# A change to a kernel

A Trainium2 kernel in raw Bass. Each change is traced through the code before it is run; then its result is given, and at the end why.

## The inputs

From the reference program:

~~~python
D_MODEL = 1024
BATCH = 1
SEQ = 256
DEPTH = 2
DEC_BATCH = 1
DEC_SEQ = 256
PAST_LEN = 128
HEAD_DIM = 64
N_Q_HEADS = 8
N_KV_HEADS = 2
Q_PER_KV = N_Q_HEADS // N_KV_HEADS
ATTN_WIDTH = N_Q_HEADS * HEAD_DIM
KV_WIDTH = N_KV_HEADS * HEAD_DIM
WINDOW = 128
ATTN_BLOCK = 128
KEY_SPAN = ATTN_BLOCK + 2 * WINDOW
ROPE_THETA = 10000.0
SSD_HEADS = 16
SSD_HEAD_DIM = 64
SSD_WIDTH = SSD_HEADS * SSD_HEAD_DIM
SSD_GROUPS = 2
SSD_HEADS_PER_GROUP = SSD_HEADS // SSD_GROUPS
SSD_STATE = 128
SSD_CONV = 5
SSD_CHUNK = 128
XBC_WIDTH = SSD_WIDTH + 2 * SSD_GROUPS * SSD_STATE
MIX_WIDTH = ATTN_WIDTH + SSD_WIDTH
IN_PROJ_WIDTH = ATTN_WIDTH + 2 * KV_WIDTH + SSD_WIDTH + XBC_WIDTH + 2 * SSD_HEADS
D_FF = 2816
FFN_CONV = 3
DEEPNORM_ALPHA = (2 * DEPTH) ** 0.25
DEEPNORM_BETA = (8 * DEPTH) ** -0.25
EPS = 1e-5
MASK_VALUE = -1e30
kernel_name = "hymba_style_bidir_ssd_swa_encoder"
_drawn_inputs = setup_inputs
def setup_inputs(seed: int = 0) -> dict:
    key = jax.random.key(seed)
    ks = jax.random.split(key, 24)
    f32 = jnp.float32
    nrm = lambda k, shape: jax.random.normal(k, shape, dtype=f32)
    dt0 = jnp.exp(jax.random.uniform(ks[9], (DEPTH, 2, SSD_HEADS), dtype=f32,
                                     minval=math.log(1e-3), maxval=math.log(1e-1)))
    return {
        "x_prompt": nrm(ks[0], (BATCH, SEQ, D_MODEL)),
        "x_sample": nrm(ks[1], (DEC_BATCH, DEC_SEQ, D_MODEL)),
        "ln_in_g": 1.0 + 0.02 * nrm(ks[2], (D_MODEL,)),
        "ln_in_b": 0.02 * nrm(ks[3], (D_MODEL,)),
        "w_in": nrm(ks[4], (DEPTH, D_MODEL, IN_PROJ_WIDTH)) * D_MODEL ** -0.5,
        "attn_sink": 0.5 * nrm(ks[5], (DEPTH, N_Q_HEADS)),
        "ssd_conv_w": nrm(ks[6], (DEPTH, SSD_CONV, XBC_WIDTH)) * SSD_CONV ** -0.5,
        "ssd_conv_b": 0.02 * nrm(ks[7], (DEPTH, XBC_WIDTH)),
        "ssd_a_log": jnp.log(jax.random.uniform(ks[8], (DEPTH, 2, SSD_HEADS), dtype=f32, minval=1.0, maxval=16.0)),
        "ssd_dt_bias": dt0 + jnp.log(-jnp.expm1(-dt0)),
        "ssd_d": 1.0 + 0.02 * nrm(ks[10], (DEPTH, SSD_HEADS)),
        "ssd_norm_g": 1.0 + 0.02 * nrm(ks[11], (DEPTH, SSD_WIDTH)),
        "w_out": nrm(ks[12], (DEPTH, MIX_WIDTH, D_MODEL)) * (MIX_WIDTH ** -0.5 * DEEPNORM_BETA),
        "ln1_g": 1.0 + 0.02 * nrm(ks[13], (DEPTH, D_MODEL)),
        "ln1_b": 0.02 * nrm(ks[14], (DEPTH, D_MODEL)),
        "w_up": nrm(ks[15], (DEPTH, D_MODEL, 2 * D_FF)) * D_MODEL ** -0.5,
        "ffn_conv_w": nrm(ks[16], (DEPTH, FFN_CONV, D_FF)) * FFN_CONV ** -0.5,
        "ffn_conv_b": 0.02 * nrm(ks[17], (DEPTH, D_FF)),
        "w_down": nrm(ks[18], (DEPTH, D_FF, D_MODEL)) * (D_FF ** -0.5 * DEEPNORM_BETA),
        "ln2_g": 1.0 + 0.02 * nrm(ks[19], (DEPTH, D_MODEL)),
        "ln2_b": 0.02 * nrm(ks[20], (DEPTH, D_MODEL)),
    }
def setup_inputs(seed=0):
    import zlib
    import numpy as np
    out = dict(_drawn_inputs(seed))
    spreads = {}
    factors = {'attn_sink': 8.0,
     'ssd_conv_b': 4.431,
     'ssd_d': 8.0,
     'ssd_norm_g': 6.741,
     'ffn_conv_b': 8.0}
    for name, (base, spread) in spreads.items():
        noise = np.random.default_rng([zlib.crc32(name.encode()), seed]).standard_normal(out[name].shape)
        drawn = base * np.exp(spread * noise) if base else spread * noise
        out[name] = __import__('jax').numpy.asarray(drawn.astype(out[name].dtype))
    for name, factor in factors.items():
        out[name] = (out[name] * factor).astype(out[name].dtype)
    return out
~~~

## The kernel

This version passes the check below. Parts that the changes do not touch are left out, as marked.

~~~python
from contextlib import ExitStack
import functools
import numpy as np
import concourse.bass as bass
from concourse import mybir
F32 = mybir.dt.float32
F32R = mybir.dt.float32r
ALU = mybir.AluOpType
ACT = mybir.ActivationFunctionType
AX_X = mybir.AxisListType.X
P = 128
DEPTH, D_MODEL, SEQ, NSEQ = 2, 1024, 256, 2
TOK = NSEQ * SEQ
BLK = 128
NBLK = TOK // BLK
HEAD = 64
QPK = 4
# ... lines 18 to 20 left out
CT = D_MODEL // P
# ... lines 22 to 25 left out
SCALE = HEAD ** -0.5
U_DT = 0
U_K, U_V, U_Q = 1, 2, 3
U_CONV = 7
N_CONV = 12
U_Z = U_CONV + N_CONV
U_OUT = 27
N_OUT = 12
U_UP = U_OUT + N_OUT
U_DOWN = U_UP + 2 * FT
UNITS = U_DOWN + FT
# ... lines 37 to 43 stand in the diff
PM = {}
PF = {}
def _columns(table, widths):
    at = 0
# ... lines 48 to 56 left out
CN_W = _columns(CN, [("ident", P), ("eps", 1), ("ln_g", CT), ("ln_b", CT), ("upper", P), ("lower", P), ("after", P),
                     ("before", P), ("cos", SEQ), ("sin", SEQ),
                     ("delta", HPG), ("neg_low", 1), ("is_a", 1), ("is_b", 1), ("a_of", 2), ("b_of", 2), ("cap_fwd", P), ("cap_bwd", P), ("fold", 32)])
PAIRS = [(g, t) for g in range(2) for t in range(NBLK)]
# ... lines 61 to 75 stand in the diff
        if U_Z <= n < U_OUT - 1:
            steps += [("SW", n - U_Z)]
        if 0 <= i < 8:
            steps += [("AS", i), ("AM", i)]
# ... lines 80 to 93 stand in the diff
            steps += [("DTT", 0), ("SX", 0), ("ROT", 4), ("SP", 0)]
        if n == 3:
            steps += [("SP2", 0)]
# ... lines 97 to 100 left out
        a = n - 19
        if a >= 1:
            steps += [("SF", a), ("SE", 3 * a + 2)]
# ... lines 104 to 111 stand in the diff
        if U_CONV <= n < U_Z:
            steps += [("F1", n), ("F2", n)]
        if 0 <= i < 8:
# ... lines 115 to 143 stand in the diff
                steps += [("SB", a + 1), ("SE", 3 * a + 3)]
            if a == 0:
                steps += [("SC", 1), ("SE", 4), ("SO", 0)]
            elif a < 7:
                steps += [("SO", a), ("SC", a + 1), ("SE", 3 * a + 4)]
# ... lines 149 to 179 left out
def trunk(nc, x_in, units, pm_d, pf_d, cn_d, gb_d, h_d, y_d):
    ctx = ExitStack()
    with ctx:
        def sb(name, shape, dt=F32):
            return ctx.enter_context(nc.sbuf_tensor(name, shape, dt))
# ... lines 185 to 193 left out
        KB = 1024
        ARENA_KB = 106
        arena_h = sb("arena_h", [P, CT * TOK])
        arena = sb("arena", [P, ARENA_KB * KB // 4])
        base_h = nc.sbuf_base - ARENA_KB * KB - CT * TOK * 4
        base = nc.sbuf_base - ARENA_KB * KB
        cn = sb("cn", [P, CN_W])
        avg = sb("avg", [P, P])
        avg_r = sb("avg_r", [P, P], F32R)
        st = sb("st", [P, NBLK, 4])
        moms = sb("moms", [P, NBLK, 2, 6])
        spare = sb("spare", [P, 1])
        pm = sb("pm", [P, PM_W])
        pf = sb("pf", [P, PF_W])
        dt = sb("dt", [P, NBLK, 32])
# ... lines 209 to 214 stand in the diff
        ha = at("ha", 0, [P, NBLK, D_MODEL])
        zs = at("zs", 0, [P, CT, TOK], start=base_h)
        bc = at("bc", 0, [P, 4, TOK])
        ropet = [at("ropet0", 0, [P, TOK]), at("ropet1", 2, [P, TOK])]
        own_w = at("own_w", 8, [P, 2, NBLK, P], F32R)
        off_w = at("off_w", 16, [P, 2, NBLK, P], F32R)
        qk = at("qk", 20, [P, 5, TOK])
        sqr = [at(f"sqr{n}", kb, [P, TOK]) for n, kb in enumerate((20, 22, 24, 26))]
        rms_sum = [at("rms_sum0", 28, [P, TOK]), at("rms_sum1", 30, [P, TOK])]
        rms_hi, rms_lo = at("rms_hi", 20, [P, TOK], F32R), at("rms_lo", 22, [P, TOK], F32R)
# ... lines 225 to 232 stand in the diff
        alo = at("alo", 66, [P, N_OUT, TOK], F32R)
        xs_tm = at("xs_tm", 50, [P, NBLK, SSD_WIDTH])
        cb = at("cb", 74, [P, 2, 8, P])
        x_d = [at("x_d0", 82, [P, 4, TOK]), at("x_d1", 0, [P, 4, TOK])]
        heads = [at(f"heads{t}", kb, [P, HPG, P], F32R) for t, kb in enumerate((20, 24, 34, 38))]
# ... lines 238 to 257 left out
        ps = ctx.enter_context(nc.psum_tensor("ps", [P, 8, 512], F32))
        def f(view):
            return view.bitcast(F32)
# ... lines 261 to 263 left out
        def pmc(name, lo=0, hi=None):
            a, b = PM[name]
            return pm[:, a + lo:(b if hi is None else a + hi)]
# ... lines 267 to 278 left out
        cum_done, own_done, off_done, heads_done = sem("cum_done"), sem("own_done"), sem("off_done"), sem("heads_done")
        ln_zeroed = sem("ln_zeroed")
        conv_center, conv_taps = sem("conv_center"), sem("conv_taps")
        conv_tanh, silu_done = sem("conv_tanh"), sem("silu_done")
        aux_full, t_evac, cb_done = sem("aux_full"), sem("t_evac"), sem("cb_done")
# ... lines 284 to 290 left out
        as_const, as_full, as_max = sem("as_const"), sem("as_full"), sem("as_max")
        as_exp, as_den, as_norm = sem("as_exp"), sem("as_den"), sem("as_norm")
        pt_done, ah_done, al_done = sem("pt_done"), sem("ah_done"), sem("al_done")
# ... lines 294 to 300 left out
        h_spilled, h_loaded, gb_loaded, affined = sem("h_spilled"), sem("h_loaded"), sem("gb_loaded"), sem("affined")
# ... lines 302 to 309 left out
        def take(use, free, counted, key, releases, counts=True):
# ... lines 311 to 315 left out
        for what, i in SCHED:
            aux = lambda key, rel, c=True: take(aux_use, aux_free, aux_counted, key, rel, c)
            if what == "DTT":
                aux(("DTT", 0), [(dtx_done, 1, 1)])
            elif what == "AA":
                aux(("AA", 0), [(own_split, 1, 1)])
            elif what == "AO":
                aux(("AO", 0), [(off_split, 2, 2)])
            elif what == "CB":
                aux(("CB", i), [(cb_done, 8, 2 * i + 2)])
            elif what == "T":
                n_t += 1
# ... lines 328 to 336 stand in the diff
                aux(("SD", i), [(y_sum, 8, i + 1)])
        AUX_N = len(aux_counted)
        def aux_bank(key):
            return 6 + aux_use[key] % 2
        def wait_aux_free(eng, L, key):
            n = aux_use[key] - 2
            if n >= 0:
                for s, per, count in aux_free[n]:
                    eng.wait_ge(s, L * per + count)
        def wait_aux_full(eng, L, key):
            eng.wait_ge(aux_full, L * AUX_N + aux_counted[key])
# ... lines 348 to 373 left out
        def transposed(s, c):
            return ps[:, TP_BANKS[s][c // 2], (c % 2) * SEQ:(c % 2 + 1) * SEQ]
        def pair_of(x, s, j):
            return x[:, 2 * j:2 * j + 2, token_cols(s)]
        def dt_raw(m):
            return raw[:, m % RING, 0:CT * 32].rearrange("p (c n) -> p c n", n=32)
        def dt_part(w, m, low):
# ... lines 381 to 386 stand in the diff
            which = "ln1" if idx % 2 else "ln2"
            (g0, g1), (b0, b1) = PF[which + "_g"], PF[which + "_b"]
            return pf[:, g0:g1], pf[:, b0:b1]
        block = ctx.enter_context(nc.Block())
        @block.sync
        def _(sp_eng):
            def load(m):
                if m >= RING:
                    sp_eng.wait_ge(unit_used, m - RING + 1)
                if m % UNITS == U_DT:
                    sp_eng.dma_start(raw[:, m % RING, 0:CT * 32], units[m][:, 0:CT * 32]).then_inc(raw_loaded[m % RING], 16)
                else:
                    sp_eng.dma_start(raw[:, m % RING, :], units[m]).then_inc(raw_loaded[m % RING], 16)
            def load_gb(idx):
                sp_eng.dma_start(gb[:], gb_d[idx].unsqueeze(0).broadcast_to((P, 2, D_MODEL))).then_inc(gb_loaded, 16)
            for t in range(2):
                sp_eng.dma_start(hb[:, t, :], x_in[t]).then_inc(x_loaded[t], 16)
            sp_eng.dma_start(cn[:, 0:CN_HEAD], cn_d[:, 0:CN_HEAD]).then_inc(cn_head, 16)
            load(0)
            load(1)
            for t in range(2, NBLK):
                sp_eng.dma_start(hb[:, t, :], x_in[t]).then_inc(x_loaded[t], 16)
            load(2)
            sp_eng.dma_start(cn[:, CN_HEAD:CN_W], cn_d[:, CN_HEAD:CN_W]).then_inc(cn_loaded, 16)
            for m in range(3, RING):
                load(m)
            for L in range(DEPTH):
                for n in range(UNITS):
                    if n == U_OUT + RING:
                        wait_aux_full(sp_eng, L, ("SD", 7))
                        load_gb(2 * L)
                        sp_eng.wait_ge(gated, L * 8 + 8)
                        sp_eng.wait_ge(seg_full, L * 8 + 8)
                        sp_eng.wait_ge(h_spilled, L * 16 + 16)
                        sp_eng.dma_start(ha[:], h_d).then_inc(h_loaded, 16)
                    if unit(L, n) >= RING:
                        load(unit(L, n))
                    if n == RING + 3:
                        sp_eng.wait_ge(ln_normed, L * 2 * NBLK + NBLK)
# ... lines 426 to 432 stand in the diff
                                                 v_tm[q * SQ:(q + 1) * SQ, :, :]).then_inc(v_spread, 16)
                    if n == U_DOWN + RING + 1:
                        wait_low(sp_eng, 2 * L + 1, 1, 1)
                        wait_low(sp_eng, 2 * L + 1, 1, 3)
                        load_gb(2 * L + 1)
            sp_eng.wait_ge(affined, (NORMS - 1) * 2 * NBLK)
            load_gb(NORMS - 1)
            for t in range(NBLK):
                for half in range(2):
                    cols = slice(half * 512, (half + 1) * 512)
                    sp_eng.wait_ge(y_ready, 2 * t + half + 1)
                    sp_eng.dma_start(y_d[t][:, cols], hb[:, t, cols]).then_inc(y_stored, 16)
            sp_eng.wait_ge(y_stored, NBLK * 2 * 16)
        @block.gpsimd
        def _(pool):
            def lows(idx):
                for s in range(NSEQ):
                    first = idx == 0 and s == 0
                    for j in () if idx == 0 and s else range(4) if first else (2, 3):
                        pool.wait_ge(ln_hi, (idx * NSEQ + s) * 4 + j + 1)
                        nc.gpsimd.tensor_tensor(pair_of(hlo, s, j), hfm[:, 2 * j:2 * j + 2, :], f(pair_of(hhi, s, j)),
                                                ALU.subtract).then_inc(entry_low if first else h_lows, 1)
            nc.gpsimd.memset(avg[:], 1.0 / D_MODEL).then_inc(avg_set, 1)
            for L in range(DEPTH):
# ... lines 457 to 470 left out
                for what, i in SCHED:
                    if what in ("S", "SH") and by_dma(unit(L, i - 1)):
                        m = unit(L, i - 1)
                        pool.wait_ge(low_minus, adds(m + 1))
                        pool.dma_start(wlo[:, m % RING, :], units[m], accum_op=ALU.add).then_inc(low_added[m % RING], 16)
                    elif what == "AN":
                        pool.wait_ge(as_den, L * 8 + i + 1)
                        for kt in range(2):
                            keys = sc[i % 2][:, :, kt * P:(kt + 1) * P]
                            nc.gpsimd.tensor_tensor(keys, keys, ast[:, i % 2, 5, :].unsqueeze(2).broadcast_to((P, QPK, P)),
                                                    ALU.mult).then_inc(as_norm, 1)
# ... lines 482 to 489 stand in the diff
                        pool.wait_ge(silu_done, L * N_CONV + i + 1)
                        c = i - 4
                        nc.gpsimd.tensor_tensor(x_d[c // 4][:, c % 4, :], xsc[:, i % 2, :],
                                                pmc("d_col", c, c + 1).broadcast_to((P, TOK)), ALU.mult).then_inc(xd_done, 1)
                    elif what == "MV":
# ... lines 495 to 497 left out
                        elif i == 2:
                            pool.wait_ge(pt_done, L * 8 + 7)
                        elif i == 3:
                            pool.wait_ge(pt_done, L * 8 + 8)
# ... lines 502 to 509 left out
        def _(act):
            A = nc.scalar.activation
# ... lines 512 to 586 left out
            for L in range(DEPTH):
                act.wait_ge(pm_loaded, L * 16 + 16)
                for what, i in SCHED:
# ... lines 590 to 644 left out
                    elif what == "SM":
# ... lines 646 to 648 left out
                        for d in range(2):
                            rows = slice(d * 64, d * 64 + 64)
# ... lines 651 to 663 left out
                    elif what == "VT":
                        wait_aux_full(act, L, ("VT", 0))
                        A(v_tm[:], ps[:, aux_bank(("VT", 0)), :].rearrange("p (t c) -> p t c", c=P),
                          ACT.Copy).then_inc(v_done, 1)
                    elif what == "SE":
                        i, kind = PRODS[i]
                        k = 3 * i + ("fwd", "bwd", "off").index(kind)
                        if kind != "off":
                            act.wait_ge(capped, 2 * (L * 8 + i) + (2 if kind == "bwd" else 1))
                            e = e_bwd if kind == "bwd" else e_fwd[i % 2]
                            A(e[:], e[:], ACT.Exp).then_inc(exp_done, 1)
                        else:
# ... lines 676 to 679 left out
                            A(e_off[i % 2][:].rearrange("p h q -> p (h q)"),
                              ps[:, b0:b0 + 2, :].rearrange("p b n -> p (b n)"), ACT.Exp).then_inc(exp_done, 1)
                    elif what == "AX":
                        act.wait_ge(as_max, L * 8 + i + 1)
                        if i >= 2:
                            act.wait_ge(pt_done, L * 8 + i - 1)
                        for j in range(QPK):
                            A(sc[i % 2][:, j, :], ps[:, 2 + j // 2, (j % 2) * SEQ:(j % 2 + 1) * SEQ], ACT.Exp, scale=SCALE,
# ... lines 688 to 696 stand in the diff
                            act.wait_ge(rms_pair, L * 7 + (1 if i < 6 else 2))
                        A(sqr[i % 4][:], zs[:, i, :], ACT.Square).then_inc(rms_sq, 1)
                    elif what == "RS":
                        act.wait_ge(rms_pair, L * 7 + 7)
                        A(rms_hi[:], rms_sum[0][:], ACT.Copy).then_inc(rms_high, 1)
                    elif what == "RMS":
                        act.wait_ge(rms_mm, L + 1)
                        A(std[:], ps[:, aux_bank(("RS", 0)), :], ACT.Sqrt, bias=cst("eps")).then_inc(rms_std, 1)
                    elif what == "RN":
                        act.wait_ge(ssd_normed, L * CT + i + 1)
                        A(ahi[:, QPK + i, :], zs[:, i, :], ACT.Copy).then_inc(sh_done, 1)
                act.wait_ge(pf_loaded, L * 16 + 16)
                layer_norm(2 * L + 1, unit(L, U_UP))
                def glu(k):
# ... lines 711 to 720 left out
                    A(gsg[:], gcv[:], ACT.Silu).then_inc(glu_silu, 1)
                    split(unit(L, n + 1 + AHEAD))
                    act.wait_ge(glu_done, L * FT + k + 1)
                    A(uhi[:, k, :], guf[:], ACT.Copy).then_inc(glu_hi, 1)
# ... lines 725 to 736 left out
        def _(pe):
            mm = nc.tensor.matmul
            def three(out, slot, cols, xhi, xlo, start, stop):
                mm(out, whi[:, slot, cols], xhi, start=start, stop=False)
                mm(out, whi[:, slot, cols], xlo, start=False, stop=False)
                return mm(out, wlo[:, slot, cols], xhi, start=False, stop=stop)
            def by_columns(slot, bank, between=None):
                for c in range(CT):
                    if between and c == CT // 2:
                        between()
# ... lines 747 to 767 stand in the diff
                for _ in range(n):
                    mm(ps[:, bank, 0:P], avg[:], avg[:], start=True, stop=True)
            def part(idx, used, n, s, kind, tiles):
                slot, bank = (used + n) % RING, (FIRST_BANK, FIRST_BANK + 1, 0)[n]
                for c in tiles:
# ... lines 773 to 778 left out
                    last = mm(out, w, x, start=c == 0 and kind == "hi hi", stop=stop, skip_group_check=True)
                    if s and stop:
                        last.then_inc(unit_used, 1)
# ... lines 782 to 866 left out
            def transposes(idx, t):
# ... lines 868 to 870 left out
                for c in range(CT):
                    last = nc.tensor.transpose(transposed(s, c)[:, (t % 2) * BLK:(t % 2 + 1) * BLK],
                                               hb[:, t, c * P:(c + 1) * P], ident)
                last.then_inc(tp_full, 1)
            def three_rows(bank, slot, xhi, xlo, start, stop):
                t, half = divmod(bank, 2)
                rows, cols = slice(t * BLK, (t + 1) * BLK), slice(half * 512, (half + 1) * 512)
# ... lines 878 to 880 left out
            def by_rows(slot, xhi, xlo, start=False, before=None, banks=range(8), ends=True):
                for b in banks:
                    if before and b in before:
                        pe.wait_ge(*before[b])
                    last = three_rows(b, slot, xhi, xlo, start, False)
                if ends:
                    last.then_inc(unit_used, 1)
            def last_units(idx, units3):
                for t in range(NBLK):
                    if t == NBLK - 1:
                        transposes(idx, 1)
                        for half in range(2):
                            for j, (slot, xhi, xlo) in enumerate(units3):
                                last = three_rows(2 * t + half, slot, xhi, xlo, False, j == LAST - 1)
# ... lines 895 to 899 left out
                    for j, (slot, xhi, xlo) in enumerate(units3):
                        for half in range(2):
                            last = three_rows(2 * t + half, slot, xhi, xlo, False, j == LAST - 1)
# ... lines 903 to 905 left out
            def final_units(units4, used):
                for t in range(NBLK):
                    for half in range(2):
                        for j, (slot, xhi, xlo) in enumerate(units4):
                            if t == 0 and half == 0:
                                wait_split(pe, used + j)
                            last = three_rows(2 * t + half, slot, xhi, xlo, False, j == FINAL - 1)
# ... lines 913 to 917 left out
            for half in range(2):
                for t in range(2):
# ... lines 920 to 922 left out
                    for c in range(4 * half, 4 * half + 4):
                        last = nc.tensor.transpose(transposed(0, c)[:, t * BLK:(t + 1) * BLK], hb[:, t, c * P:(c + 1) * P], ident)
# ... lines 925 to 929 left out
            for L in range(DEPTH):
                for what, i in SCHED:
# ... lines 932 to 950 left out
                    elif what == "G":
# ... lines 952 to 958 left out
                        if k >= QPK:
                            pe.wait_ge(sl_done, L * CT + k - QPK + 1)
                        by_rows(unit(L, i) % RING, ahi[:, k, :], alo[:, k, :], k == 0, before,
                                (13 - rms_bank, rms_bank) if k < 3 else range(8))
                    elif what == "GT":
                        wait_split(pe, unit(L, U_UP) - 1)
                        pe.wait_ge(sl_done, L * CT + CT)
                        last_units(2 * L + 1, [(unit(L, U_OUT + k) % RING, ahi[:, k, :], alo[:, k, :])
                                               for k in range(N_OUT - LAST, N_OUT)])
                    elif what == "GA":
# ... lines 969 to 971 left out
                            pe.wait_ge(capped, 2 * (L * 8 + 8))
                        elif u == U_OUT and 0 in banks:
                            pe.wait_ge(zs_done, L * CT + CT)
                        else:
                            pe.wait_ge(exp_done, L * 24 + 24)
                        pe.wait_ge(al_done, L * 4 + 4)
                        by_rows(unit(L, u) % RING, ahi[:, u - U_OUT, :], alo[:, u - U_OUT, :], u == U_OUT, banks=banks, ends=False)
                    elif what == "DTT":
                        pe.wait_ge(dt_copied, L + 1)
                        for t in range(NBLK):
                            last = mm(ps[:, aux_bank((what, i)), t * 32:(t + 1) * 32],
                                      zt[0:64, t * BLK:(t + 1) * BLK], cst("fold")[0:64, :], start=True, stop=True)
                        last.then_inc(aux_full, 1)
                    elif what == "AA":
# ... lines 986 to 989 left out
                        for t in range(NBLK):
                            for d, w in enumerate(("upper", "lower")):
# ... lines 992 to 996 left out
                                last = mm(out, logs, ident, start=False, stop=True, skip_group_check=True)
                        last.then_inc(aux_full, 1)
                    elif what == "AO":
                        wait_aux_free(pe, L, (what, i))
                        for t in range(NBLK):
# ... lines 1002 to 1008 left out
                            last = mm(out, logs, ident, start=False, stop=True, skip_group_check=True)
                        last.then_inc(aux_full, 1)
                    elif what == "T":
                        pe.wait_ge(silu_done, L * N_CONV + i + 1)
                        wait_aux_free(pe, L, (what, i))
                        src = bc[:, i, :] if i < 4 else xsc[:, i % 2, :]
                        for t in range(NBLK):
                            last = nc.tensor.transpose(ps[:, aux_bank((what, i)), t * BLK:(t + 1) * BLK],
                                                       src[:, t * BLK:(t + 1) * BLK], ident)
                        last.then_inc(aux_full, 1)
                    elif what == "CB":
                        pe.wait_ge(silu_done, L * N_CONV + 4)
                        wait_aux_free(pe, L, (what, i))
                        b = i // 2
                        for g in range(2):
                            last = mm(ps[:, aux_bank((what, i)), g * SEQ:(g + 1) * SEQ], bc[:, g, i * BLK:(i + 1) * BLK],
                                      bc[:, 2 + g, b * SEQ:(b + 1) * SEQ], start=True, stop=True)
                        last.then_inc(aux_full, 1)
                    elif what == "VT":
                        pe.wait_ge(proj_copied, L * 6 + 2)
                        wait_aux_free(pe, L, (what, i))
                        for t in range(NBLK):
                            last = nc.tensor.transpose(ps[:, aux_bank((what, i)), t * BLK:(t + 1) * BLK],
                                                       zt[:, t * BLK:(t + 1) * BLK], ident)
                        last.then_inc(aux_full, 1)
                    elif what == "SB":
                        g, t = PAIRS[i]
                        if i == 0:
                            pe.wait_ge(as_const, 1)
                            pe.wait_ge(own_done, L * 2 + 2)
                            pe.wait_ge(as_exp, L * 8 + 8)
                            pe.wait_ge(al_done, L * 4 + 4)
                        else:
                            pe.wait_ge(capped, 2 * (L * 8 + i))
                            pe.wait_ge(exp_done, L * 24 + 3 * i)
                        if g == 0:
                            pe.wait_ge(heads_done, L * NBLK + t + 1)
                        for d in range(2):
                            for n in range(2):
                                rows = slice(d * 64 + n * 32, d * 64 + n * 32 + 32)
                                last = mm(ps[:, 2 + 2 * ((3 * i + d) % 2) + n, :], own_w[rows, g, t, :],
                                          heads[t][rows, 4 * n:4 * n + 4, :].rearrange("p h q -> p (h q)"),
                                          start=True, stop=True)
                        last.then_inc(own_full, 1)
                    elif what == "SF":
# ... lines 1054 to 1057 left out
                        for n in range(2):
                            last = mm(ps[:, 2 + 2 * (i % 2) + n, :], off_w[:, g, t ^ 1, :],
                                      heads[t][:, 4 * n:4 * n + 4, :].rearrange("p h q -> p (h q)"), start=True, stop=True)
                        last.then_inc(seg_full, 1)
                    elif what == "SD":
# ... lines 1063 to 1068 left out
                        for c in range(4):
                            for own in (True, False):
                                for half in range(2):
# ... lines 1072 to 1074 left out
                                    last = mm(ps[half * HEAD:(half + 1) * HEAD, bank, c * P:(c + 1) * P],
# ... lines 1076 to 1078 left out
                    elif what == "AS":
# ... lines 1080 to 1084 left out
                        for n in range(2):
                            for g in range(2):
                                rows = slice(g * HEAD, (g + 1) * HEAD)
                                last = mm(ps[:, 2 + g, n * SEQ:(n + 1) * SEQ],
# ... lines 1089 to 1127 left out
        def _(dve):
# ... lines 1129 to 1254 left out
            def chain(ins):
                count[0] += 1
                ins.then_inc(link, 1)
# ... lines 1258 to 1263 stand in the diff
                    elif what in ("F", "F1", "F2", "F3") and U_CONV <= i < U_Z:
                        j = i - U_CONV
                        dve.wait_ge(conv_center, L * N_CONV + j + 1)
                        dst = cv[:, j % 2, :].rearrange("p (b s) -> p b s", b=NSEQ)
# ... lines 1268 to 1273 left out
                        V.scalar_tensor_tensor(out=dst[:, :, lo:hi], in0=src[:, :, lo + s:hi + s],
                                               scalar=pmc("conv_w", 5 * j + tap, 5 * j + tap + 1),
                                               in1=dst[:, :, lo:hi], op0=ALU.mult, op1=ALU.add).then_inc(conv_taps, 1)
                    elif what == "SIL2" and i not in SILU_POOL:
                        dve.wait_ge(conv_tanh, L * N_CONV + i + 1)
                        if i - 1 in SILU_POOL:
                            dve.wait_ge(silu_done, L * N_CONV + i)
                        x = bc[:, i, :] if i < 4 else xsc[:, i % 2, :]
                        V.scalar_tensor_tensor(out=x, in0=x, scalar=1.0, in1=cv[:, i % 2, :],
                                               op0=ALU.add, op1=ALU.mult).then_inc(silu_done, 1)
# ... lines 1284 to 1290 stand in the diff
                        dve.wait_ge(tanh_done, L * CT + c + 1)
                        V.scalar_tensor_tensor(out=zs[:, c, :], in0=zt[:], scalar=1.0, in1=ps[:, i % 2, :],
                                               op0=ALU.add, op1=ALU.mult).then_inc(zs_done, 1)
                    elif what == "SX":
                        X, AB = sp[:, 0, :], sp[:, 1, :]
                        wait_aux_full(dve, L, ("DTT", 0))
                        bias = pmc("dt_bias").unsqueeze(1).broadcast_to((P, NBLK, 32))
                        V.tensor_tensor(X.rearrange("p (t c) -> p t c", c=32),
                                        ps[:, aux_bank(("DTT", 0)), 0:128].rearrange("p (t c) -> p t c", c=32),
                                        bias, ALU.add).then_inc(dtx_done, 1)
# ... lines 1301 to 1332 left out
                    elif what == "SM":
# ... lines 1334 to 1336 left out
                        for d in range(2):
                            rows = slice(d * 64, d * 64 + 64)
# ... lines 1339 to 1350 left out
                        for d in range(2):
                            rows = slice(d * 64, d * 64 + 64)
# ... lines 1353 to 1389 left out
                    elif what == "SY":
# ... lines 1391 to 1394 left out
                        V.scalar_tensor_tensor(out=y, in0=y, scalar=0.5,
                                               in1=ps[:, aux_bank(("SD", i)), :].rearrange("p (n q) -> p n q", q=BLK),
                                               op0=ALU.mult, op1=ALU.add).then_inc(y_sum, 1)
                    elif what == "SG":
                        g, t = PAIRS[i]
                        y = x_d[g][:, :, t * BLK:(t + 1) * BLK]
                        dve.wait_ge(y_sum, L * 8 + i + 1)
                        dve.wait_ge(zs_done, L * CT + 4 * g + 4)
                        z = zs[:, 4 * g:4 * g + 4, t * BLK:(t + 1) * BLK]
                        V.scalar_tensor_tensor(out=z, in0=y, scalar=0.5, in1=z, op0=ALU.mult, op1=ALU.mult).then_inc(gated, 1)
                    elif what == "AM":
                        t, m = ATTN[i]
# ... lines 1407 to 1420 stand in the diff
                            dve.wait_ge(as_norm, 2 * (L * 8 + i - 1))
                        den = ast[:, i % 2, 5, :]
                        chain(V.tensor_tensor(den, ast[:, i % 2, 3, :], ast[:, i % 2, 4, :], ALU.add))
                        V.reciprocal(den, den).then_inc(as_den, 1)
# ... lines 1425 to 1439 stand in the diff
                        if i > 3:
                            dve.wait_ge(rms_pair, L * 7 + i - 2)
                        out = rms_sum[0 if i == 1 else 1]
                        V.tensor_tensor(out[:], sqr[(i - 1) % 4][:], sqr[i % 4][:], ALU.add).then_inc(rms_pair, 1)
                        if i > 1:
                            dve.wait_ge(rms_pair, L * 7 + i - 1)
                            V.tensor_tensor(rms_sum[0][:], rms_sum[0][:], rms_sum[1][:], ALU.add).then_inc(rms_pair, 1)
                    elif what == "RS":
                        dve.wait_ge(rms_high, L + 1)
                        V.tensor_tensor(rms_lo[:], rms_sum[0][:], f(rms_hi[:]), ALU.subtract).then_inc(rms_low, 1)
# ... lines 1450 to 1458 left out
                    elif what == "RN":
# ... lines 1460 to 1464 left out
                        V.tensor_tensor(alo[:, QPK + i, :], zs[:, i, :], f(ahi[:, QPK + i, :]), ALU.subtract).then_inc(sl_done, 1)
# ... lines 1466 to 1600 left out
~~~

## The check

Each version is built for the chip and then run in the instruction-level simulator with its race detector on. The run must end, and the outputs must be finite and agree with the reference within bounds. A version can fail by a data race, a semaphore race, a deadlock, NaN or inf, wrong values, a read of memory that it has not written, or a refusal by the build. The simulator fills memory that was never written with NaN and refuses most reads of bytes that still belong to an earlier tile.

## Change 1, to the kernel above

~~~diff
--- before.py
+++ after.py
@@ -37,7 +37,7 @@
 RING = 5
 AHEAD = RING - 1
 BY_DMA = range(11, 31)
-SILU_POOL = range(1, 8)
+SILU_POOL = range(1, 4)
 SQ = 32
 LAST = 3
 FINAL = 4
@@ -61,15 +61,16 @@
 PRODS = [(i, kind) for i in range(len(PAIRS)) for kind in ("fwd", "bwd", "off")]
 CN_HEAD = CN["upper"][0]
 ATTN = [(t, m) for t in range(NBLK) for m in range(2)]
-A0 = 7
-AV_AT = {A0 + 4: 0, A0 + 6: 1, A0 + 8: 2, A0 + 9: 3}
+A0 = 8
+AV_AT = {A0 + 6: 0, A0 + 9: 1}
+CB_AT = {12: (0, 1), 13: (2,), 15: (3,)}
 TOP = float(np.finfo(np.float32).max)
 def mixer_schedule():
     steps = []
     for n in range(U_OUT):
         i = n - A0
         if n in AV_AT:
-            steps += [("AV", AV_AT[n])]
+            steps += [("AVP", AV_AT[n]), ("AV", 2 * AV_AT[n]), ("AV", 2 * AV_AT[n] + 1)]
         steps += [("G", n), ("E", n)]
         if n == 18:
             steps += [("SE", 0)]
@@ -80,14 +81,12 @@
         if n - 1 - U_CONV in SILU_POOL:
             steps += [("SIL2", n - 1 - U_CONV)]
         if i == 8:
-            steps += [("PT", 7)]
+            steps += [("PT", 7), ("SIL2", n - 1 - U_CONV), ("XS", n - 1 - U_CONV)]
         j = n - 2 - U_CONV
-        if n in (13, 15):
-            steps += [("CB", n - 12)]
+        if n in CB_AT:
+            steps += [("CB", c) for c in CB_AT[n]]
         if 4 <= j < N_CONV:
             steps += [("T", j)]
-        if n in (12, 14):
-            steps += [("CB", n - 12)]
         if U_CONV < n < U_Z - 1:
             steps += [("SL", n - 1 + AHEAD)]
         if n == 1:
@@ -104,8 +103,8 @@
         if 0 <= i < 8:
             steps += [("AX", i)]
         steps += [("SH" if n >= U_CONV else "S", n + AHEAD)]
-        if 1 <= i <= 8 and n - 1 - U_CONV >= 4:
-            steps += [("XS", n - 1 - U_CONV)]
+        if n in (16, 17):
+            steps += [("MV", 1 if n == 16 else 3)]
         steps += [("F", n)]
         if n == 5:
             steps += [("AA", 0), ("AO", 0), ("SM", 0)]
@@ -115,29 +114,29 @@
             steps += [("AD", i), ("AN", i)]
         if U_CONV <= n < U_Z:
             steps += [("F3", n)]
-        if i == 1:
-            steps += [("SIL2", n - 1 - U_CONV)]
         if 1 <= i < 8:
             steps += [("PT", i - 1)]
+        if 1 <= i < 8 and n - 1 - U_CONV not in SILU_POOL:
+            steps += [("SIL2", n - 1 - U_CONV), ("XS", n - 1 - U_CONV)]
+        if n == 15:
+            steps += [("MV", 0)]
         if n == 18:
             steps += [("SE", 1), ("SF", 0)]
         if U_CONV <= n < U_Z:
             steps += [("SILU", n - U_CONV)]
+            if n == 17:
+                steps += [("SB", 0), ("SC", 0)]
             if not 0 <= i < 8:
                 steps += [("SIL2", n - U_CONV)]
             if n == 18:
                 steps += [("SE", 2)]
-            if n == 17:
-                steps += [("MV", 2), ("MV", 3)]
             if n - U_CONV >= 4 and i >= 8:
                 steps += [("XS", n - U_CONV)]
+            if n == 16:
+                steps += [("MV", 2)]
             if n == U_Z - 1:
                 steps += [("SL", n - 1 + AHEAD)]
-        if 15 <= n < 17:
-            steps += [("MV", n - 15)]
-        if n == 17:
-            steps += [("SB", 0), ("SC", 0)]
-        elif a >= 0:
+        if a >= 0:
             if a >= 1:
                 steps += [("SD", a - 1)]
             if a < 7:
@@ -209,6 +208,7 @@
         cum_a = sb("cum_a", [P, TOK])
         neg_a = sb("neg_a", [P, 32])
         ast = sb("ast", [P, 2, 6, QPK])
+        less_sink = sb("less_sink", [P, 2 * QPK])
         def at(name, kb, shape, dtype=F32, start=None):
             return nc.alloc_sbuf_tensor_at(name, shape, dtype, offset=(base if start is None else start) + int(kb * KB))
         hb = at("hb", 0, [P, NBLK, D_MODEL], start=base_h)
@@ -225,8 +225,8 @@
         v_tm = at("v_tm", 30, [P, NBLK, P])
         zt = at("zt", 32, [P, TOK])
         sc = [at("sc0", 34, [P, QPK, SEQ]), at("sc1", 38, [P, QPK, SEQ])]
-        v_rep = at("v_rep", 90, [P, TOK // SQ, P])
-        p_t = [at("p_t0", 98, [P, 2, SEQ // SQ, QPK, SQ]), at("p_t1", 0, [P, 2, SEQ // SQ, QPK, SQ], start=base_h)]
+        v_rep = at("v_rep", 0, [P, TOK // SQ, P], start=base_h)
+        p_t = at("p_t", 90, [P, 4, SEQ // SQ, QPK, SQ])
         cv = at("cv", 8, [P, 2, TOK], start=base_h)
         xsc = at("xsc", 12, [P, 2, TOK], start=base_h)
         ahi = at("ahi", 42, [P, N_OUT, TOK], F32R)
@@ -328,9 +328,9 @@
                 aux(("T", i), [(t_evac, 8, n_t)])
             elif what == "VT":
                 aux(("VT", 0), [(v_done, 1, 1)])
-            elif what == "AV":
-                aux(("AV", i, "first"), [(al_done, 4, i + 1)], False)
-                aux(("AV", i), [(al_done, 4, i + 1)])
+            elif what == "AVP":
+                aux(("AVP", i, "first"), [(al_done, 4, 2 * i + 2)], False)
+                aux(("AVP", i), [(al_done, 4, 2 * i + 2)])
             elif what == "RS" and i == 0:
                 aux(("RS", 0), [(rms_std, 1, 1)], False)
             elif what == "SD":
@@ -381,6 +381,8 @@
             return w[:, m % RING, :].rearrange("p (c n) -> p c n", n=P)[:, :, 32 * low:32 * low + 32]
         def token_cols(s):
             return slice(s * SEQ, (s + 1) * SEQ)
+        def valued(t):
+            return ps[:, 4:8, t % 2 * QPK * SQ:(t % 2 + 1) * QPK * SQ].rearrange("p a (j q) -> p a j q", q=SQ)
         def norm_columns(idx):
             if idx == 0:
                 return cst("ln_g"), cst("ln_b")
@@ -426,7 +428,7 @@
                         sp_eng.dma_start(h_d, hb[:]).then_inc(h_spilled, 16)
                     if n == U_CONV + RING:
                         sp_eng.wait_ge(v_done, L + 1)
-                        sp_eng.wait_ge(own_done, L * 2 + 2)
+                        sp_eng.wait_ge(h_spilled, L * 16 + 16)
                         for a in range(P // SQ):
                             for q in range(BLK // SQ):
                                 sp_eng.dma_start(v_rep[a * SQ:(a + 1) * SQ, q::BLK // SQ, :],
@@ -482,8 +484,7 @@
                     elif what == "SIL2" and i in SILU_POOL:
                         pool.wait_ge(conv_tanh, L * N_CONV + i + 1)
                         pool.wait_ge(silu_done, L * N_CONV + i)
-                        x = bc[:, i, :] if i < 4 else xsc[:, i % 2, :]
-                        nc.gpsimd.tensor_tensor(x, x, cv[:, i % 2, :], ALU.mult).then_inc(silu_done, 1)
+                        nc.gpsimd.tensor_tensor(bc[:, i, :], bc[:, i, :], cv[:, i % 2, :], ALU.mult).then_inc(silu_done, 1)
                     elif what == "XS":
                         if i == 8:
                             pool.wait_ge(cb_done, L * 8 + 8)
@@ -688,9 +689,9 @@
                               bias=ast[:, i % 2, 1, j:j + 1], accum_out=ast[:, i % 2, 3, j:j + 1])
                         A(ast[:, i % 2, 4, :], ast[:, i % 2, 2, :], ACT.Exp).then_inc(as_exp, 1)
                     elif what == "AV":
-                        wait_aux_full(act, L, ("AV", i))
+                        wait_aux_full(act, L, ("AVP", i // 2))
                         A(ahi[:, 0:QPK, i * BLK:(i + 1) * BLK].rearrange("p j (a q) -> p a j q", q=SQ),
-                          ps[:, 4:8, 0:QPK * SQ].rearrange("p a (j q) -> p a j q", q=SQ), ACT.Copy).then_inc(ah_done, 1)
+                          valued(i), ACT.Copy).then_inc(ah_done, 1)
                     elif what == "SQ":
                         act.wait_ge(gated, L * 8 + (4 if i < 4 else 8))
                         if i >= 4:
@@ -747,21 +748,21 @@
                     last = three(ps[:, bank, :], slot, slice(c * P, (c + 1) * P), hhi[:, c, :], hlo[:, c, :],
                                  c == 0, c == CT - 1)
                 last.then_inc(unit_used, 1)
-            def values(L, t):
+            def values(L, b):
                 pe.wait_ge(v_spread, (L + 1) * 256)
-                pe.wait_ge(pt_done, L * 8 + 2 * t + 2)
-                wait_aux_free(pe, L, ("AV", t, "first"))
-                wait_aux_free(pe, L, ("AV", t))
-                if t:
-                    pe.wait_ge(al_done, L * 4 + t)
+                pe.wait_ge(pt_done, L * 8 + 4 * b + 4)
+                wait_aux_free(pe, L, ("AVP", b, "first"))
+                wait_aux_free(pe, L, ("AVP", b))
+                if b:
+                    pe.wait_ge(al_done, L * 4 + 2)
                 blocks = SEQ // SQ
                 for kb in range(blocks):
                     for a in range(P // SQ):
                         rows = slice(a * SQ, (a + 1) * SQ)
                         for g in range(2):
-                            last = mm(ps[g * HEAD:(g + 1) * HEAD, 4 + a, 0:QPK * SQ],
-                                      v_rep[rows, (t // 2) * blocks + kb, g * HEAD:(g + 1) * HEAD],
-                                      p_t[t % 2][rows, :, kb, 2 * g:2 * g + 2, :],
+                            last = mm(ps[g * HEAD:(g + 1) * HEAD, 4 + a, 0:2 * QPK * SQ],
+                                      v_rep[rows, b * blocks + kb, g * HEAD:(g + 1) * HEAD],
+                                      p_t[rows, :, kb, 2 * g:2 * g + 2, :],
                                       start=kb == 0, stop=kb == blocks - 1, skip_group_check=True)
                 last.then_inc(aux_full, 1)
             def keep_warm(n, bank):
@@ -1258,6 +1259,7 @@
                 dve.wait_ge(link, count[0])
             for L in range(DEPTH):
                 dve.wait_ge(pm_loaded, L * 16 + 16)
+                chain(V.tensor_scalar(less_sink[:], pmc("sink"), -1.0, None, ALU.mult))
                 for what, i in SCHED:
                     if what in ("S", "SL"):
                         split(unit(L, i))
@@ -1284,7 +1286,7 @@
                     elif what == "F" and i >= U_Z:
                         c = i - U_Z
                         if c == 0:
-                            wait_aux_full(dve, L, ("AV", 3))
+                            wait_aux_full(dve, L, ("AVP", 1))
                         if c == 4:
                             wait_aux_full(dve, L, ("T", N_CONV - 1))
                             dve.wait_ge(xd_done, L * 8 + 8)
@@ -1407,14 +1409,14 @@
                         dve.wait_ge(as_full, L * 8 + i + 1)
                         sink = pmc("sink", m * QPK, (m + 1) * QPK)
                         top, minus, sink_in = (ast[:, i % 2, n, :] for n in range(3))
+                        less = less_sink[:, m * QPK:(m + 1) * QPK]
                         o = 1 - t % 2
                         other = ps[:, 2:4, :].rearrange("p b (j k) -> p (b j) k", k=SEQ)[:, :, o * P:(o + 1) * P]
                         chain(V.scalar_tensor_tensor(out=other, in0=cst("after" if t % 2 else "before").unsqueeze(1).broadcast_to((P, QPK, P)),
                                                      scalar=MASK / SCALE, in1=other, op0=ALU.mult, op1=ALU.add))
                         chain(V.tensor_reduce(top, ps[:, 2:4, :].rearrange("p b (j k) -> p (b j) k", k=SEQ), AX_X, ALU.max))
-                        chain(V.scalar_tensor_tensor(out=top, in0=top, scalar=SCALE, in1=sink, op0=ALU.mult, op1=ALU.max))
-                        chain(V.tensor_scalar(minus, top, -1.0, None, ALU.mult))
-                        V.tensor_tensor(sink_in, sink, top, ALU.subtract).then_inc(as_max, 1)
+                        chain(V.scalar_tensor_tensor(out=minus, in0=top, scalar=-SCALE, in1=less, op0=ALU.mult, op1=ALU.min))
+                        V.tensor_tensor(sink_in, sink, minus, ALU.add).then_inc(as_max, 1)
                     elif what == "AD":
                         dve.wait_ge(as_exp, L * 8 + i + 1)
                         if i >= 2:
@@ -1425,15 +1427,15 @@
                     elif what == "AV":
                         dve.wait_ge(ah_done, L * 4 + i + 1)
                         V.tensor_tensor(alo[:, 0:QPK, i * BLK:(i + 1) * BLK].rearrange("p j (a q) -> p a j q", q=SQ),
-                                        ps[:, 4:8, 0:QPK * SQ].rearrange("p a (j q) -> p a j q", q=SQ),
+                                        valued(i),
                                         f(ahi[:, 0:QPK, i * BLK:(i + 1) * BLK]).rearrange("p j (a q) -> p a j q", q=SQ),
                                         ALU.subtract).then_inc(al_done, 1)
                     elif what == "PT":
                         t, m = ATTN[i]
                         dve.wait_ge(as_norm, 2 * (L * 8 + i) + 2)
                         if t >= 2:
-                            wait_aux_full(dve, L, ("AV", t - 2))
-                        V.transpose(p_t[t % 2][:, m, :, :, :].rearrange("p k j q -> p j k q"),
+                            wait_aux_full(dve, L, ("AVP", 0))
+                        V.transpose(p_t[:, t % 2 * 2 + m, :, :, :].rearrange("p k j q -> p j k q"),
                                     sc[i % 2][:].rearrange("p j (k q) -> p j k q", q=SQ)).then_inc(pt_done, 1)
                     elif what == "RP":
                         dve.wait_ge(rms_sq, L * CT + i + 1)
~~~

### Trace

**Step 1. Hunks in order.**
- `SILU_POOL` becomes 1..3.
- `A0` goes from 7 to 8; `AV_AT={14:0,17:1}`; new `CB_AT`; each entry emits AVP b, AV 2b, AV 2b+1.
- At i==8, SIL2 8 and XS 8 are added; the CB steps move to n=12,12,13,15.
- XS early slot is replaced by MV 1 (n=16) and MV 3 (n=17).
- SIL2/XS come after PT on the DVE; MV 0 at n=15, MV 2 at n=16; SB 0/SC 0 move ahead of SIL2 10.
- New `less_sink` [128,8].
- `v_rep` moves to base_h 0–8 KiB; one `p_t` at arena 90–106 KiB.
- Aux uses: two per AVP, released at `al_done` 2b+2.
- `valued(t)`: banks 4–7, columns (t%2)·128 to +128.
- SP waits on `h_spilled` instead of `own_done`.
- Pool SIL2 works on `bc` only.
- ACT AV waits on AVP i//2 and reads `valued(i)`.
- `values(L,b)`: output 256 columns wide, `pt_done` 4b+4.
- DVE: `less_sink` write, F wait on AVP 1, AM rewritten, AV reads `valued(i)`, PT slot t%2·2+m.

**Step 2. Is every SIL2 and XS still issued once, in order?**
- SIL2 0 at n=7 (i=−1, DVE); 1, 2, 3 on Pool at n=9, 10, 11; 4..7 on the DVE at n=12..15; 8 and 9 at n=16; 10 at 17; 11 at 18.
- That gives 12, matching `N_CONV`.
- DVE SIL2 4 waits `silu_done` 4 because 3 is in `SILU_POOL`, so increments from the two engines cannot cross.
- XS 4..7 at n=12..15, then 8, 9, 10, 11: eight in all, matching `xd_done, L * 8 + 8`.
- XS 8 overwrites `bc` through `x_d1` only after `cb_done` 8, which CB 3 supplies at n=15.

**Step 3. Shapes and values of the wider matmul.**
- The rhs `p_t[rows, :, kb, 2g:2g+2, :]` is [32,4,2,32], which is 256 columns. The output `0:2*QPK*SQ` is also 256, inside one bank.
- Column order is (t%2, m, j', q). `valued(t)` takes 128 columns as (m j') q, the order the old single-block read had.
- Each row tile a writes its own bank 4+a. The groups g=0 and g=1 sit on partitions 0–63 and 64–127, so one `start` does not clear the other's bits.
- `p_t` is 4·8·4·32·4 = 16384 bytes, so 90+16 = 106 = `ARENA_KB`, an exact fit.
- The call site of `values` is left out.

**Step 4. AM arithmetic.** `min(-SCALE·top, -sink)` equals `-max(SCALE·top, sink)`, and `sink + minus` is the old `sink - top`. `less_sink` is written after the `pm_loaded` wait under `chain`, before the first AM. Its last reader in layer 0 is also chained. The values are unchanged.

**Step 5. Does PT 4 waiting forward deadlock?**
- PT 4 (t=2, n=13) waits on aux_full of AVP 0, which is scheduled at n=14.
- `values(0)` needs `pt_done` 4 (PT 3, n=12) and `v_spread`.
- Aux order is CB0, CB1, CB2, T4, AVP0-first, AVP0. Its free waits are therefore `cb_done` 6 and `t_evac` 1.
- CB 2 and T 4 are scheduled ahead of PT 4 within n=13. T 4 needs `silu_done` 5, from n=12.
- Nothing PE needs lies behind PT 4 on the DVE in the printed lines.
- `values(1)` needs PT 7 (n=16), T6 and T7 evacuated, and `al_done` 2; all come earlier.
- SB 0 needs `al_done` 4 (AV 3 opens n=17 on the DVE) and `heads_done` 1 (MV 0, n=15). No cycle forms.

**Step 6. Aux bank reuse.** T5 waits on the release of AVP0-first and CB3 on that of AVP0, both `al_done` 2. Banks 6 and 7 are thus overwritten only after DVE AV 1. Banks 4 and 5 are covered for b=1 by `pe.wait_ge(al_done, L * 4 + 2)` and for SB 0 by `al_done` 4. The number of uses drops by four, so bank parity per layer is kept.

**Step 7. Moved SBUF buffers.**
- `v_rep` overlays `hb` block 0–1. The spill reads `hb`, and `sp_eng.wait_ge(h_spilled, L * 16 + 16)` closes that. The `v_done` wait follows a PE step issued after the transposes of `hb`.
- `zs[:, 0]` overlays `v_rep`. The first write waits `("AVP", 1)`, which is incremented by the last matmul reading it.
- PT 4..7 overwrite `p_t` slots 0..3 only after AVP 0.
- `heads2` and `heads3` overlay `sc0` and `sc1`; the waits `pt_done` 7 and 8 still match PT 6 and PT 7.
- MV 0 follows AN 7 on Pool, which waited `as_den` 8.
- The dropped `own_done` wait guarded 90–98 KiB, now written by PT 0 at n=9 and PT 1 at n=10. The earlier tenants of those bytes are in lines left out.

**Step 8. New neighbours on ACT and DVE in the AV steps.**
Before the change each AV had its own matmul group, and `pe.wait_ge(al_done, L * 4 + t)` held the next group. ACT AV t+1 could therefore not start until DVE AV t had ended. That wait now exists only between b=0 and b=1. Layer 0, n=14:
- ACT AV 0 waits on AVP 0, reads banks 4–7 columns 0:128, and raises `ah_done` to 1.
- ACT AV 1 runs `wait_aux_full(act, L, ("AVP", i // 2))` with the same count, already met. It reads banks 4–7 columns 128:256 on all 128 partitions.
- DVE AV 0 runs `dve.wait_ge(ah_done, L * 4 + i + 1)` with value 1, then reads banks 4–7 columns 0:128 on all partitions.

Is there a line ordering ACT AV 1 with DVE AV 0? The ACT handler is printed whole and holds no wait on `al_done`. The DVE waits for 1, not 2. The two steps are adjacent in the schedule, and after the end of ACT AV 0 nothing orders one behind the other, each with 512 elements per partition over the same four banks.

The Trainium skill, "PSUM — Partial Sum Buffer", states that two engines on one bank and quadrant at once collide. It includes a ScalarE read against a VectorE read and disjoint columns of the bank, and colliding readers mostly get wrong data. The bytes differ, but the bank and quadrant are the same. The pair AV 3 (ACT) against AV 2 (DVE) repeats this at n=17, and both pairs recur in layer 1.

**Step 9. Weighing.** Counts, shapes, arithmetic and the forward wait of PT 4 close on printed lines. The unordered ScalarE and VectorE reads of banks 4–7 in step 8 are present on every schedule, first at n=14 of layer 0. The write of `p_t` over 90–98 KiB without `own_done` is only a possible fault, and it would fall in the same class. The remaining doubt is whether the detector reports a read-against-read conflict on disjoint columns; if it does not, the version would likely pass. The forecast is a PSUM bank conflict between ACT AV 1 and DVE AV 0.

Verdict before the run: it fails with a data race (chance of passing: 33 in 100).

### Result

The version failed with a data race.

~~~text
PsumBankConflict: PSUM bank conflict (core 0): DVE READ(ps) and the earlier Activation READ(ps) both use PSUM bank 4, partitions 0-31, and nothing orders them: the earlier instruction is Activation instruction #137 and engine DVE is only synchronized with Activation instructions through #136.
Prior Instruction I-1098 : ACT Activation wait:S[aux_full]>=9 out=[dt.float32r@ahi_75_set+128:[[6144, 128], [32, 4], [512, 4], [1, 32]]] in=[dt.float32@ps_set+2176:[[4096, 128], [512, 4], [1, 128]], 0, 1, 0] func=ActivationFunctionType.Copy  update:S[ah_done]++1
Current Instruction I-9869 : DVE TensorTensor wait:S[ah_done]>=1 out=[dt.float32r@alo_76_set:[[6144, 128], [32, 4], [512, 4], [1, 32]]] in=[dt.float32@ps_set+2048:[[4096, 128], [512, 4], [1, 128]], dt.float32@ahi_75_set:[[6144, 128], [32, 4], [512, 4], [1, 32]]] op=AluOpType.subtract  update:S[al_done]++1
~~~

## Trying a fix

Step 8 found this fault. The message's earlier instruction reads `ps_set+2176`, 128 columns past the DVE's `ps_set+2048`: ACT AV 1 against DVE AV 0, ordered only by `ah_done` 1. The repair must separate each pair; waiting for both ScalarE copies also covers AV 3 against AV 2.

~~~diff
--- before.py
+++ after.py
@@ -1426,5 +1426,5 @@
                         V.reciprocal(den, den).then_inc(as_den, 1)
                     elif what == "AV":
-                        dve.wait_ge(ah_done, L * 4 + i + 1)
+                        dve.wait_ge(ah_done, L * 4 + 2 * (i // 2) + 2)
                         V.tensor_tensor(alo[:, 0:QPK, i * BLK:(i + 1) * BLK].rearrange("p j (a q) -> p a j q", q=SQ),
                                         valued(i),
~~~

DVE AV 0 and 1 now wait for `ah_done` 2, and AV 2 and 3 for 4, plus 4 per layer. Both ScalarE reads of a pair then precede both VectorE reads. ACT AV 1 waits only on AVP 0, so no cycle forms; `values(1)` still waits for `al_done` 2. No space is added. The main risk is a second fault hidden by the early stop, such as the dropped `own_done` wait over bytes whose earlier tenants are left out. Chance of passing: 80 in 100.

The patched version passed the check.

The pass confirms that waiting for both ScalarE copies orders the pairs the trace named, and no second fault showed; the version was not run on a chip. The patch cures the fault. The try's words "ordered only by `ah_done` 1" need a correction: that count puts DVE AV 0 after ACT AV 0, and nothing ordered DVE AV 0 against ACT AV 1. A wait on `al_done` before ACT AV 1 and 3 would be another place to mend; no run tested that.

## Why change 1 failed

The Trainium skill, "PSUM — Partial Sum Buffer", gives the rule: two engines on one bank and quadrant at once collide, even read against read on disjoint columns. In the earlier passing kernel, `pe.wait_ge(al_done, L * 4 + t)` held each group until the previous DVE read had ended.

By that page a chip would be harmed: overlapping reads raise `PSUM_COLLISION` and mostly return wrong data (not run).

The trace in hindsight. Step 8 decided it. The message settles step 9's doubt: a read-against-read conflict on disjoint columns is reported.

Step 6 holds at "drops by four, so bank parity per layer is kept": uses go from 8 to 4, and an even drop keeps parity.

Steps 3, 5 and 7 rested partly on left-out lines (the `values` call, the `cb_done` and `t_evac` producers, earlier tenants of 90–98 KiB). The patched version keeps `p_t` at 90 KiB and the SP wait without `own_done`, and it passed, so the check found no fault in that suspicion.

To carry over. When matmul groups are merged so that several evacuation steps follow one PE signal, list the PSUM banks and quadrants that ScalarE's next step and VectorE's current step read or write. Disjoint columns do not separate them; a different bank or quadrant does, and so does a wait that orders those two steps.
